# A change to a kernel

A Trainium2 kernel in raw Bass. Each change is traced through the code before it is run; then its result is given, and at the end why.

## The inputs

From the reference program:

~~~python
D_MODEL = 1024
BATCH = 1
SEQ = 512
DEPTH = 2
GRID_W = 64
CTX_LEN = 256
EPS = 1e-6
NEG_INF = -1e30
NA_HEADS = 8
NA_HEAD_DIM = 64
NA_WIDTH = NA_HEADS * NA_HEAD_DIM
NA_WIN_ROWS = 8
NA_WIN_COLS = 16
NA_COL_BLOCK = 16
NA_KEY_COLS = 32
SG_GROUPS = 4
SG_GROUP_DIM = 128
SG_WIDTH = SG_GROUPS * SG_GROUP_DIM
SG_CHUNK = 128
MLA_HEADS = 8
MLA_Q_RANK = 256
MLA_KV_RANK = 128
MLA_NOPE_DIM = 64
MLA_ROPE_DIM = 32
MLA_V_DIM = 64
MLA_QK_DIM = MLA_NOPE_DIM + MLA_ROPE_DIM
MLA_BLOCK = 128
ROPE_BASE = 10000.0
N_BRANCHES = 3
BRANCH_WIDTH = 512
PEER_HEADS = 8
PEER_KEYS = 128
PEER_EXPERTS = PEER_KEYS * PEER_KEYS
PEER_QUERY_DIM = 256
PEER_HALF = PEER_QUERY_DIM // 2
PEER_TOPK = 16
PEER_TOKEN_BLOCK = 128
IN_COLS = 3 * NA_WIDTH + MLA_Q_RANK + MLA_KV_RANK + MLA_ROPE_DIM + 2 * SG_WIDTH + N_BRANCHES * D_MODEL
kernel_name = "hybrid_na_sgmlp_mla_peer_diffusion_block"
~~~

The reference program's inputs, by name, type and shape:

~~~text
x: float32 [1, 512, 1024]
c: float32 [1, 1024]
ctx: float32 [1, 256, 1024]
c_ctx: float32 [1024]
w_mod: float32 [2, 1024, 6144]
b_mod: float32 [2, 6144]
g_norm1: float32 [2, 1024]
w_in: float32 [2, 1024, 6048]
na_g_q: float32 [2, 64]
na_g_k: float32 [2, 64]
na_rpb: float32 [2, 8, 15, 31]
sg_g: float32 [2, 512]
sg_w: float32 [2, 4, 128, 128]
sg_b: float32 [2, 4, 128]
mla_g_cq: float32 [2, 256]
mla_w_uq: float32 [2, 256, 768]
mla_g_ckv: float32 [2, 128]
mla_w_uk: float32 [2, 128, 512]
mla_w_uv: float32 [2, 128, 512]
mla_g_qn: float32 [2, 64]
mla_g_qr: float32 [2, 32]
mla_g_kn: float32 [2, 64]
mla_g_kr: float32 [2, 32]
w_branch: float32 [2, 3, 512, 1024]
w_out: float32 [2, 1024, 1024]
g_norm2: float32 [2, 1024]
peer_w_q: float32 [2, 1024, 2048]
peer_k1: float32 [2, 128, 128]
peer_k2: float32 [2, 128, 128]
peer_u: float32 [2, 16384, 1024]
peer_v: float32 [2, 16384, 1024]
~~~

## The kernel

This version passes the check below. Parts that the changes do not touch are left out, as marked.

~~~python
import concourse.bass as bass
from concourse import mybir
from contextlib import ExitStack
import numpy as np
P = 128
D, SEQ, CTX, LAYERS = 1024, 512, 256, 2
T = CTX + SEQ
N = 256
DK = D // P
EPS = 1e-6
GRID_W, ROWS = 64, SEQ // 64
HEADS, HD = 8, 64
NA_W = HEADS * HD
WIN_R, WIN_C = 8, 16
Q_RANK, KV_RANK, ROPE, QK = 256, 128, 32, 96
SG_W, GROUPS = 512, 4
C_Q, C_K, C_V = 0, NA_W, 2 * NA_W
C_CQ = 3 * NA_W
C_CKV = C_CQ + Q_RANK
C_KR = C_CKV + KV_RANK
C_U = C_KR + ROPE
C_SV = C_U + SG_W
C_GATE = C_SV + SG_W
PH, PK, TOPK, NEXP = 8, 128, 16, 128 * 128
NEG = -3.0e38
GELU_C = 0.7978845608028654
W_SLOTS, W_LEN = 5, 1024
U_RING, V_RING, IDX_RING, DG_RING = 6, 4, 22, 8
DIAG_LEAD, SUM_LAG = 2, 11
PAIRS = 8
CTX_S, A_S, B_S = 0, 1, 2
SEL_KV, SEL_CQ, SEL_64, SEL_QK = 32, 64, 96, 128
RUN = 128
def constants():
    f = np.float32
    ident = np.eye(P, dtype=f)
    ones = np.full((P, 1), 1.0 / D, f)
    rot = np.zeros((P, ROPE), f)
    for j in range(16):
        rot[80 + j, j] = -1.0
        rot[64 + j, 16 + j] = 1.0
    t = np.arange(SEQ)
    nf = ROPE // 4
    inv = (np.float32(10000.0) ** (-np.arange(nf, dtype=f) / np.float32(nf))).astype(f)
    ang = np.concatenate([(t // GRID_W).astype(f)[:, None] * inv, (t % GRID_W).astype(f)[:, None] * inv], -1)
    cs = np.zeros((P, 2, SEQ), f)
    for a in (64, 80):
        cs[a:a + 16, 0] = np.cos(ang).T
        cs[a:a + 16, 1] = np.sin(ang).T
    iota = np.tile(np.arange(16, dtype=f)[None, :], (P, 1))
    fold = np.zeros((P, 2), f)
    for g in range(4):
        fold[32 * g, 0] = fold[32 * g + 1, 1] = 1.0
    half = np.zeros((P, 64), f)
    half[np.arange(P), np.arange(P) % 64] = 1.0
    sel = np.zeros((P, 160), f)
    sel[:, SEL_KV] = 1.0 / KV_RANK
    sel[:, SEL_CQ] = 1.0 / Q_RANK
    sel[:64, SEL_64] = sel[64:, SEL_64 + 1] = 1.0 / 64
    sel[:64, SEL_QK] = 1.0 / 64
    sel[64:96, SEL_QK + 1] = 1.0 / 32
    return np.concatenate([ident, ones, rot, cs.reshape(P, -1), iota.reshape(P, -1), fold, half,
                           sel], axis=1)
N_CONST = P + 1 + ROPE + 2 * SEQ + 16 + 2 + 64 + 160
def program(nc, x, ctx_in, na_bias, sg_w, sg_b, peer_u, peer_v, w_mod, w_q, w_k, w_v, w_cq, w_ckv, w_kr, w_uq, w_uk,
            w_u, w_sv, w_gate, w_branch, w_out, w_pq, peer_k, cond, columns, const, out):
    F, U32 = mybir.dt.float32, mybir.dt.uint32
    ALU, ACT, AX = mybir.AluOpType, mybir.ActivationFunctionType, mybir.AxisListType
    u_rows = peer_u.rearrange("l e d -> (l e) d")
    v_rows = peer_v.rearrange("l e d -> (l e) d")
    with ExitStack() as stack:
        def sb(name, shape, dt=F):
            return stack.enter_context(nc.sbuf_tensor(name, shape, dt))[tuple(slice(None) for _ in shape)]
        def sem(name):
            return stack.enter_context(nc.semaphore(name))
        X = sb("X", [P, DK, T])
        consts = sb("consts", [P, N_CONST])
        ident = consts[:, 0:P]
        ones = consts[:, P:P + 1].broadcast_to([P, P])
        rot = consts[:, P + 1:P + 1 + ROPE]
        o = P + 1 + ROPE
        cosT = consts[:, o:o + SEQ]
        sinT = consts[:, o + SEQ:o + 2 * SEQ]
        o += 2 * SEQ
        iota16 = consts[:, o:o + 16].unsqueeze(1).broadcast_to([P, 16, 16])
        fold = consts[:, o + 16:o + 18]
        half_id = consts[:, o + 18:o + 82]
        o += 82
        sel = consts[:, o:o + 160]
        smalls = sb("smalls", [P, LAYERS, 76])
        modraw = [smalls[:, l, 0:48] for l in range(LAYERS)]
        gain_of = [smalls[:, l, 48:76] for l in range(LAYERS)]
        modcs = sb("modc", [P, LAYERS, 48, 2])
        modc_of = [modcs[:, l] for l in range(LAYERS)]
# ... lines 95 to 108 left out
        kT = sb("kT", [P, 2, PK])
        scores = sb("scores", [P, 2, 16, PK])
        h2T = sb("h2T", [P, DK, N])
        h2cur = sb("h2cur", [P, 2, D])
        ub = sb("ub", [P, U_RING, D])
        vb = sb("vb", [P, V_RING, D])
        modrow = sb("modrow", [P, N])
        cS = sb("cS", [P, DK, 32])
        cT = vb[:, 0, 768:784].rearrange("p (k n) -> p k n", k=DK)
        tokout = sb("tokout", [P, DK, P])
        topv = sb("topv", [P, 2, 16])
        topi = sb("topi", [P, 2, 16], U32)
        topif = sb("topif", [P, 2, 16])
        cand = sb("cand", [P, 256])
        cwk = sb("cwk", [P, 256])
        wk, oh = cwk[:, 0:PK], cwk.rearrange("p (k j) -> p k j", k=16)
# ... lines 125 to 133 left out
        R_LEN = 16640
        region = sb("region", [P, R_LEN])
        def at(off, n):
            assert off + n <= R_LEN
            return region[:, off:off + n]
        def at3(off, a, n):
            return at(off, a * n).rearrange("p (a n) -> p a n", a=a)
# ... lines 141 to 151 left out
        E = 11776
        bias = at3(E, 2, 512)
        pr = at3(E + 1024, 3, 768)
        ptr = at3(E + 3328, 2, 768)
        sqn = at3(E, DK, N)
        rn_mg = at(E + 4352, N)
        rn_of = [rn_keep[:, 0, :], rn_keep[:, 0, :], rn_keep[:, 1, :]]
        sq = at3(E + 2304, 3, N)
        rs = at(E + 3072, N)
        rtmp = at(E + 3328, N)
        sig, prod = at3(E, 3, N), at3(E + 768, 2, N)
        vg = at3(E + 1280, 2, 512)
        sgtmp = at3(E + 2304, 2, 512)
        bsb = at3(E + 3328, 4, P)
        qr = at3(E + 3840, 2, N)
        banks = stack.enter_context(nc.psum_tensor("banks", [P, 8, 512], F))
        bank_full = [sem(f"bank_full{b}") for b in range(8)]
        bank_free = [sem(f"bank_free{b}") for b in range(8)]
        w_full = [sem(f"w_full{s}") for s in range(W_SLOTS)]
        w_done = sem("w_done")
        const_in = sem("const_in")
        x_in = sem("x_in")
        c_in = sem("c_in")
        c_done = sem("c_done")
        cs_zero = sem("cs_zero")
        eps_ready = sem("eps_ready")
        small_in = sem("small_in")
        gs_done = sem("gs_done")
        modrow_ready = sem("modrow_ready")
        nsq_ready = sem("nsq_ready")
        xn_ready = sem("xn_ready")
# ... lines 183 to 202 left out
        v_used = sem("v_used")
# ... lines 204 to 211 left out
        acc_copied = sem("acc_copied")
        misc_full = sem("misc_full")
        misc_free = sem("misc_free")
        out_in = sem("out_in")
        ACC, MISC = (0, 1), 2
        RING = (3, 4, 5, 6, 7)
        def bank(b):
            return banks[:, b, :]
        loads, load_at, released = [], {}, {}
        def add_load(name, src):
            load_at[name] = len(loads)
            loads.append((name, src))
# ... lines 224 to 226 left out
        TILES = [(0, 2), (0, 3), (0, 4), (0, 5), (0, 0), (0, 1), (1, 2), (1, 3), (1, 4), (1, 5)]
        tile_no = {lt: n for n, lt in enumerate(TILES)}
        def topk_step():
            u, part = divmod(bgs["front"], 7)
            assert part < 6 or bgs["a"] >= PAIRS * (u - IDX_RING + 1)
            bgs["front"] += 1
            plan.append(("topk", u, part) if part < 4 else ((("gnorm", u), ("relay", u), ("index", u))[part - 4]))
        def misc_clear():
            if bgs["front"] % 7 == 6:
                topk_step()
# ... lines 237 to 270 left out
        def emit(step, cost=0.0):
            plan.append(step)
            pace["cost"] += cost
            if pace["steps"] is None or not pace["marks"]:
                return
            step_cost = pace["steps"][len(pace["marks"]) - 1]
            pace["owed"] += cost
            while pace["owed"] >= step_cost:
                pace["owed"] -= step_cost
                if not bg_step():
                    pace["owed"] = 0.0
        def mark():
            pace["marks"].append(pace["cost"])
        def until_tail(tile):
            while pace["steps"] is not None and bgs["a"] < PAIRS * PH * (tile + 1):
                bg_step()
        def until_front(tile):
            while pace["steps"] is not None and bgs["d"] <= PAIRS * PH * tile:
                bg_step()
            while pace["steps"] is not None and bgs["front"] < 7 * PH * (tile + 1):
                topk_step()
        fences = [0]
        def fence():
            fences[0] += 1
            emit(("fence", fences[0]))
        mods = []
        def some_mods(n):
            for _ in range(n):
                if mods:
                    l, c = mods.pop(0)
                    for hf in range(2):
                        add_load((l, "mod", c, hf), w_mod[l, c, hf])
                    if c not in (0, 8):
                        emit(("modt", l, c - 1), 0.4)
                    emit(("modr", l, c), 1.2)
                    if c in (7, 23):
                        emit(("modt", l, c), 0.4)
                        emit(("gains", l, 0 if c == 7 else 1))
        def item(key, raws, p0, p1, picks, row, spread, gains, dest, rope=None, load=None):
            return dict(key=key, raws=raws, p0=p0, p1=p1, pick=picks, row=row, spread=spread, gain=gains, dest=dest,
                        rope=rope, load=load)
# ... lines 312 to 330 left out
        def cq_items(l, s, dst, row):
            return [item((l, s, "cq", a), [("h", DK, P)], 0, P, [(SEL_CQ, 0, P)], row, [(0, P, row)], [G_CQ + a],
                         dst[:, a, :], load=((l, s, "cq", a), w_cq[l, a])) for a in range(2)]
        def kq_stage(l, s, queries):
            t0 = N * s
            again = 1 if l == 0 and s == CTX_S and queries else 0
            emit(("norm", l, s, "kq" if s or queries else "kc"), 6.0)
            emit(("h_wait", "kq"))
            loc = t0 - CTX
            kdst = nakc if s == 0 else nakl[:, :, loc:loc + N]
            items = []
            for what, g, dst, src in ((("q", G_Q, naq[s], w_q), ("k", G_K, kdst, w_k)) if queries else (("k", G_K, kdst, w_k),)):
                for ch in range(4):
                    r = len(items) * 2
                    items.append(item((l, s, what, ch, again), [("h", DK, P)], 0, P, [(SEL_64, 0, P)], r,
                                      [(0, 64, r), (64, P, r + 1)], [g], dst[:, ch, :],
                                      load=((l, s, what, ch, again), src[l, ch])))
            r = len(items) * 2
            items.append(item((l, s, "ckv", again), [("h", DK, P)], 0, P, [(SEL_KV, 0, P)], r, [(0, P, r)], [G_CKV],
                              ckvT[:, t0:t0 + N], load=((l, s, "ckv", again), w_ckv[l, 0])))
            items.append(item((l, s, "kr", again), [("h", DK, ROPE)], 64, 96, [(SEL_QK, 64, 96)], r, [(64, 96, r + 1)], [G_KR],
                              krT[64:96, t0:t0 + N], rope=krT[64:96, t0:t0 + N] if s else None,
                              load=((l, s, "kr", again), w_kr[l, 0])))
            if queries and s != B_S:
                items.extend(cq_items(l, s, cq_keep, 20))
            name = ("kq", s, again)
            batches[(l, name)] = items
            def values():
                for c in range(4):
                    add_load((l, s, "v", c, again), w_v[l, c])
                emit(("values", l, s, again), 14.0)
                some_mods(4)
            run_batch(l, s, name, items, 3.9, values)
# ... lines 364 to 381 left out
        def na_stage(l, segments):
            units = []
            for s in segments:
                for t in (0, 1):
                    for h in range(HEADS):
                        p0, ch = 64 * (h % 2), h // 2
                        rows, cols = slice(p0, p0 + 64), slice(64 * h, 64 * h + 64)
                        un = dict(key=(l, s, "na", t, h), q=naq[s][rows, ch, t * P:(t + 1) * P], po=p0,
                                  dest=aT[s][rows, ch, t * P:(t + 1) * P], bias=None)
                        if s:
                            un["k"] = [(nakl[rows, ch, :], 512), (nakc[rows, ch, :], 256)]
                            un["v"] = [vnal[:, a, cols] for a in range(4)] + [vnac[:, a, cols] for a in range(2)]
                            un["bias"] = len(bias_order)
                            bias_order.append((fences[0], un["key"], na_bias[l, h, 2 * (s - 1) + t]))
                        else:
                            un["k"] = [(nakc[rows, ch, :], 256)]
                            un["v"] = [vnac[:, a, cols] for a in range(2)]
                        units.append(un)
            units_of[(l, segments[0], "na")] = units
            run_units(l, segments[0], "na", units, 5.4 if segments[0] else 2.6, lambda i: some_mods(1))
        def mla_stage(l, s):
            km, vm, qm = (km_l, vm_l, qm_l) if s else (km_c, vm_c, qm_c)
            t0, nk = N * s, (T if s else N)
            emit(("kr_rows", l, s))
            if s == B_S:
                emit(("renorm", l, s, "mla"), 0.5)
                emit(("h_wait", "mla"))
                name = ("cq", s)
                batches[(l, name)] = cq_items(l, s, cqT_b, 0)
                run_batch(l, s, name, batches[(l, name)], 3.9)
            for grp in range(2):
                add_load((l, s, "uq", grp), w_uq[l, grp])
                add_load((l, s, "uk", grp), w_uk[l, grp])
                items, r = [], 0
                for hh in range(4):
                    items.append(item((l, s, "mq", grp, hh), [("cq", 2, QK, hh * QK, 4 * QK)], 0, QK, [(SEL_QK, 0, QK)], r,
                                      [(0, 64, r), (64, 96, r + 1)], [G_QQ], qm[0:QK, hh, :],
                                      rope=qm[64:96, hh, :] if s else None, load=((l, s, "uq", grp), None)))
                    r += 2
                for hh in range(4):
                    for k0 in range(0, nk, N):
                        items.append(item((l, s, "mk", grp, hh, k0), [("ckv", k0, 64, hh * 64)], 0, 64, [(SEL_64, 0, 64)], r,
                                          [(0, 64, r)], [G_KN], km[0:64, hh, k0:k0 + N], load=((l, s, "uk", grp), None)))
                        r += 1
                assert r <= 32
                name = ("hd", s, grp)
                batches[(l, name)] = items
                def values(grp=grp):
                    for m in range(nk // N):
                        emit(("vm", l, s, grp, m), 1.0)
                run_batch(l, s, name, items, 1.4, values)
                units = []
                for t in (0, 1):
                    for hh in range(4):
                        h = 4 * grp + hh
                        p0 = 64 * (h % 2)
                        cols = slice(64 * hh, 64 * hh + 64)
                        ks = [(km[0:QK, hh, 0:512], 512), (km[0:QK, hh, 512:768], 256)] if s else [(km[0:QK, hh, 0:N], N)]
                        units.append(dict(key=(l, s, "mla", t, h), q=qm[0:QK, hh, t * P:(t + 1) * P], po=p0, k=ks, bias=None,
                                          v=[vm[:, a, cols] for a in range(nk // P)],
                                          dest=mT[p0:p0 + 64, h // 2, t * P:(t + 1) * P]))
                units_of[(l, s, ("mla", grp))] = units
                run_units(l, s, ("mla", grp), units, 5.4 if s else 2.6, lambda i: some_mods(1) if i % 2 else None)
# ... lines 445 to 484 left out
                    emit(("sc", l, s, cc - 1), 0.8)
                if cc == 2:
                    mark()
                if cc and cc % 2 == 0:
                    bgs["avail"] += 1
            bgs["avail"] += PH
        def layer_tail(l, s):
            mla_stage(l, s)
            fence()
            if l == 0 and s == CTX_S:
                mods.extend((1, c) for c in range(24))
            merge_stage(l, s)
            query_stage(l, s)
            fence()
        def schedule(steps):
            for a in (plan, loads, pace["marks"], bias_order, mods):
                a.clear()
            for a in (load_at, batches, units_of, bsb_no):
                a.clear()
            fences[0] = 0
            pace.update(owed=0.0, cost=0.0, steps=steps)
            bgs.update(avail=0, front=0, d=0, g=0, a=0, rate=1)
            mods.extend((0, c) for c in range(8))
            some_mods(8)
            mods.extend((0, c) for c in range(8, 24))
            kq_stage(0, CTX_S, False)
            fence()
            for l in range(LAYERS):
                for s in (A_S, B_S):
                    if l:
                        until_tail(tile_no[(0, 2 * s + 1)])
                    kq_stage(l, s, True)
                    fence()
                if l:
                    mark()
                    until_tail(tile_no[(0, 1)])
                    kq_stage(l, CTX_S, False)
                    fence()
                na_stage(l, (A_S, B_S))
                fence()
                layer_tail(l, A_S)
                layer_tail(l, B_S)
                if l == 0:
                    kq_stage(0, CTX_S, True)
                    fence()
                    na_stage(0, (CTX_S,))
                    fence()
                    layer_tail(0, CTX_S)
            while steps is not None and bg_step():
                pass
        schedule(None)
        marks = pace["marks"] + [pace["cost"]]
        schedule([(b - a) / RUN for a, b in zip(marks, marks[1:])])
        jobs = {}
        misc_no = {}
        block = stack.enter_context(nc.Block())
        def whole(eng, key):
            b, turn = jobs[key]
            eng.wait_ge(bank_full[b], turn + 1)
            return bank(b)
        def emptied(eng, key):
            b, turn = jobs[key]
            eng.wait_ge(bank_free[b], turn + 1)
        def frees(ins, key):
            ins.then_inc(bank_free[jobs[key][0]], 1)
        def w_value(name):
            n = ring_no[name]
            return n % W_SLOTS, 16 * (n // W_SLOTS + 1)
        ring_names = [name for name, _ in loads if name[0] != "bias"]
        ring_no = {name: n for n, name in enumerate(ring_names)}
        def fence_wait(eng, n):
            eng.drain().then_inc(stage_end, 1)
            eng.wait_ge(stage_end, 3 * n)
# ... lines 558 to 560 left out
        def _(pe):
# ... lines 562 to 565 left out
            def fill(key):
                b = RING[cnt["job"] % len(RING)]
                cnt["job"] += 1
                if b == cnt["held"]:
                    b = RING[cnt["job"] % len(RING)]
                    cnt["job"] += 1
                jobs[key] = (b, used[b])
                if used[b]:
                    pe.wait_ge(bank_free[b], used[b])
                used[b] += 1
                return bank(b)
            def fills(ins, key):
                ins.then_inc(bank_full[jobs[key][0]], 1)
            def weights(name):
                s, v = w_value(name)
                pe.wait_ge(w_full[s], v)
                return wring[:, s, :]
            def last_by_bank(name, key):
                released[name] = (bank_full[jobs[key][0]], jobs[key][1] + 1)
            def last_by_count(name, ins):
                cnt["wd"] += 1
                ins.then_inc(w_done, 1)
                released[name] = (w_done, cnt["wd"])
            def feature(key, load, src, terms=DK, step=P, wo=0, release=True):
                bk = fill(key)
                w = weights(load)
                for k in range(terms):
                    ins = nc.tensor.matmul(bk[:, 0:N], w[:, k * step + wo:k * step + wo + P], src[:, k, :],
                                           start=(k == 0), stop=(k == terms - 1))
                fills(ins, key)
                if release:
                    last_by_bank(load, key)
# ... lines 598 to 614 left out
            def misc_job(kind):
                m = cnt["misc"]
                cnt["misc"] += 1
                misc_no[kind] = m
                if m:
                    pe.wait_ge(misc_free, m)
                return bank(MISC)
            pe.wait_ge(const_in, 16)
            pe.wait_ge(c_done, 1)
            for step in plan:
                op = step[0]
                if op == "modr":
                    _, l, n = step
                    key = (l, "modr", n)
                    bk = fill(key)
                    for hf in range(2):
                        name = (l, "mod", n, hf)
                        w = weights(name)
                        for g in range(4):
                            k = 4 * hf + g
                            ins = nc.tensor.matmul(bk[32 * g:32 * g + 32, 0:256], cS[:, k, :], w[:, g * 256:(g + 1) * 256],
                                                   start=(hf == 0), stop=(hf == 1), tile_position=(0, 32 * g))
                        if hf == 0:
                            last_by_count(name, ins)
                    fills(ins, key)
                    last_by_bank((l, "mod", n, 1), key)
                elif op == "modt":
                    _, l, n = step
                    key = (l, "modt", n)
                    bk = fill(key)
                    cnt["mod"] += 1
                    pe.wait_ge(modrow_ready, cnt["mod"])
                    for a in range(2):
                        ins = nc.tensor.matmul(bk[:, 2 * a:2 * a + 2], modrow[:, a * P:(a + 1) * P], fold,
                                               start=True, stop=True)
                    fills(ins, key)
                elif op == "norm":
                    key = step
                    bk = fill(key)
                    cnt["nsq"] += 1
                    pe.wait_ge(nsq_ready, cnt["nsq"])
                    for k in range(DK):
                        ins = nc.tensor.matmul(bk[:, 0:N], ones, sqn[:, k, :], start=(k == 0), stop=(k == DK - 1))
                    fills(ins, key)
                elif op == "h_wait":
                    cnt["h"] += 1
                    pe.wait_ge(h_ready, cnt["h"])
                    h_src[0] = hT_of[step[1]]
                elif op == "raw":
# ... lines 664 to 691 left out
                elif op == "stat":
# ... lines 693 to 695 left out
                    cnt["sq"] += 1
                    pe.wait_ge(sq_ready, cnt["sq"])
                    which, q0, q1 = it["pick"][0]
                    off = which - it["row"]
# ... lines 700 to 826 left out
                elif op == "fence":
                    fence_wait(pe, step[1])
                elif op == "head":
                    tile = step[1]
                    tt = tile % 2
                    for g in range(2):
                        for hf in range(2):
                            bk = misc_job(("head", tile, g, hf))
                            for j in range(4):
                                tok = tt * P + 64 * g
                                for r in range(2):
                                    ins = nc.tensor.matmul(bk[64 * r:64 * r + 64, j * P:(j + 1) * P],
                                                           h2T[:, 4 * hf + j, tok:tok + 64], ident, start=True, stop=True,
                                                           tile_position=(0, 64 * r))
                            ins.then_inc(misc_full, 1)
                elif op == "relay":
                    u = step[1]
                    bk = misc_job(("relay", u))
                    pe.wait_ge(vals_ready, u + 1)
                    pairs = vals[:, u % 2, :].rearrange("p (q r) -> p q r", r=2)
                    for g in range(2):
                        for r in range(2):
                            ins = nc.tensor.matmul(bk[64 * r:64 * r + 64, 16 * g:16 * g + 16], ident[:, 64 * g:64 * g + 64],
                                                   pairs[:, :, r], start=True, stop=True, tile_position=(0, 64 * r))
                    ins.then_inc(misc_full, 1)
                elif op == "sum":
                    _, u, r = step
# ... lines 854 to 856 left out
                    if first and tile:
                        pe.wait_ge(acc_copied, 2 * tile)
                    pe.wait_ge(diag_ready, 2 * p + 2)
                    for g in range(2):
                        n = 2 * p + g
                        pe.wait_ge(v_full[n % V_RING], 16 * (n // V_RING + 1))
                    for a in range(2):
                        for g in range(2):
                            n = 2 * p + g
                            ins = nc.tensor.matmul(bank(ACC[a])[64 * g:64 * g + 64, :], dg[:, n % DG_RING, :],
                                                   vb[:, n % V_RING, a * 512:(a + 1) * 512], start=first, stop=last,
                                                   tile_position=(0, 64 * g), skip_group_check=True)
                    ins.then_inc(v_used, 1)
                elif op == "tail":
                    tile = step[1]
                    pe.wait_ge(acc_copied, 2 * tile + 2)
                    for hf in range(2):
                        bk = misc_job(("tail", tile, hf))
                        for j in range(4):
                            ins = nc.tensor.transpose(bk[:, j * P:(j + 1) * P], tokout[:, 4 * hf + j, :], ident)
                        ins.then_inc(misc_full, 1)
        @block.scalar
        def _(act):
            chain = [0]
            cnt = dict(mod=0, xn=0, neg=0, sgt=0, sgv=0, sigs=0, gs=0)
            last_spread, last_tail = [None], [None]
            t_hist, o_hist, sig_hist, mod_keys = [], [], [], []
            def link(ins):
                chain[0] += 1
                ins.then_inc(act_chain, 1)
                act.wait_ge(act_chain, chain[0])
            act.wait_ge(c_in, 16)
            act.wait_ge(cs_zero, 1)
            link(nc.scalar.activation(cS[:, :, 0:2], cT[:, :, :], ACT.Sigmoid))
            act.wait_ge(x_in, 16 * 3)
            act.wait_ge(eps_ready, 1)
            act.wait_ge(small_in, 16)
            act.wait_ge(const_in, 16)
            for step in plan:
                op = step[0]
                if op == "modr":
                    _, l, n = step
                    key = (l, "modr", n)
                    bk = whole(act, key)
                    if mod_keys:
                        whole(act, mod_keys[-1])
                    frees(nc.scalar.activation(modrow, bk[:, 0:256], ACT.Copy), key)
                    emptied(act, key)
                    act.sem_inc(modrow_ready, 1)
                    mod_keys.append((l, "modt", n))
                    cnt["mod"] += 1
                elif op in ("norm", "renorm"):
                    _, l, s, kind = step
                    t0 = N * s
                    if op == "norm":
                        if kind == "n2":
                            emptied(act, (l, s, "out", 7))
                        elif l:
                            act.wait_ge(misc_free, misc_no[("tail", tile_no[(0, 2 * s + 1)], 1)] + 1)
                        nc.scalar.activation(sqn, X[:, :, t0:t0 + N], ACT.Square).then_inc(nsq_ready, 1)
                        bk = whole(act, step)
# ... lines 918 to 1041 left out
                elif op == "topk" and step[2] == 2:
                    u = step[1]
                    act.wait_ge(best_ready, u + 1)
                    if u >= 2:
                        act.wait_ge(misc_full, misc_no[("relay", u - 2)] + 1)
                    nc.scalar.activation(vals[:, u % 2, 16:32], best, ACT.Exp, bias=nbest,
                                         accum_out=gsum[:, u % 2:u % 2 + 1]).then_inc(gate_exp, 1)
                elif op == "head":
                    tile = step[1]
                    if tile:
                        act.wait_ge(u_used, 128 * tile)
                    for g in range(2):
                        for hf in range(2):
                            act.wait_ge(misc_full, misc_no[("head", tile, g, hf)] + 1)
                            nc.scalar.activation(h2cur[:, g, 512 * hf:512 * hf + 512], bank(MISC),
                                                 ACT.Copy).then_inc(misc_free, 1)
                elif op == "gelu":
                    u = step[1]
                    act.wait_ge(z_ready, u + 1)
                    nc.scalar.activation(tanh[:, u % 2, :], zarg[:, u % 2, :], ACT.Tanh).then_inc(tanh_ready, 1)
                elif op == "diag":
# ... lines 1063 to 1066 left out
                    if p >= DG_RING // 2:
                        act.wait_ge(v_used, p - DG_RING // 2 + 1)
                    for g in range(2):
                        n = 2 * p + g
                        j = 2 * r + g
                        nc.scalar.activation(dg[:, n % DG_RING, :], half_id, ACT.Copy,
                                             scale=wgt[:, u % 2, j:j + 1]).then_inc(diag_ready, 1)
                elif op == "tail":
                    tile = step[1]
                    act.wait_ge(v_used, 64 * (tile + 1))
                    if last_tail[0] is not None:
                        act.wait_ge(misc_full, misc_no[("tail", last_tail[0], 1)] + 1)
                    last_tail[0] = tile
                    for a in range(2):
                        nc.scalar.activation(tokout[:, 4 * a:4 * a + 4, :], bank(ACC[a]).rearrange("p (k q) -> p k q", k=4),
                                             ACT.Copy).then_inc(acc_copied, 1)
        @block.vector
        def _(dve):
            chain = [0]
            cnt = dict(sc=0, bias=0, sgt=0, sigs=0, gexp=0, kt=0)
            t_hist = []
            def link(ins):
                chain[0] += 1
                ins.then_inc(dve_chain, 1)
                dve.wait_ge(dve_chain, chain[0])
            def topk_part(u, part):
# ... lines 1093 to 1102 left out
                elif part == 2:
# ... lines 1104 to 1112 left out
                    link(nc.vector.max(best[:, 8:16], cwk))
                    nc.vector.tensor_scalar(nbest, best[:, 0:1], -1.0, None, ALU.mult).then_inc(best_ready, 1)
                    link(nc.vector.max_index(pos[:, 8:16], best[:, 8:16], cwk))
                else:
# ... lines 1117 to 1122 left out
                        link(nc.vector.tensor_tensor(oh, oh, topif[:, a, :].unsqueeze(1).broadcast_to([P, 16, 16]), ALU.mult))
                        link(nc.vector.tensor_reduce(expert[:, a, :], oh, axis=AX.X, op=ALU.add))
                    link(nc.vector.scalar_tensor_tensor(out=vals[:, u % 2, 0:16], in0=expert[:, 0, :], scalar=float(PK),
                                                        in1=expert[:, 1, :], op0=ALU.mult, op1=ALU.add))
            dve.wait_ge(c_in, 16)
            dve.wait_ge(act_chain, 1)
            nc.vector.tensor_tensor(cS[:, :, 0:2], cS[:, :, 0:2], cT[:, :, :], ALU.mult).then_inc(c_done, 1)
            dve.wait_ge(small_in, 16)
            for l in range(LAYERS):
                for g, f in ((G_Q, 0.125), (G_QQ, float(QK) ** -0.5)):
                    link(nc.vector.tensor_scalar(gain_of[l][:, g:g + 1], gain_of[l][:, g:g + 1], f, None, ALU.mult))
            dve.wait_ge(const_in, 16)
            dve.wait_ge(x_in, 16 * 3)
            for step in plan:
# ... lines 1137 to 1155 left out
                elif op in ("norm", "renorm"):
# ... lines 1157 to 1162 left out
                    for k in range(DK):
                        nc.vector.tensor_tensor(hT_of[kind][:, k, :], X[:, k, t0:t0 + N], rn, ALU.mult).then_inc(xn_ready, 1)
                elif op == "root":
                    _, l, name = step
# ... lines 1167 to 1198 left out
                        link(nc.vector.tensor_reduce(st[:, 0:1], whole(dve, un["key"] + ("s", 1))[:, 0:256], axis=AX.X,
                                                     op=ALU.max, negate=True))
# ... lines 1201 to 1209 left out
                        nc.vector.tensor_reduce(st[:, 2:3], whole(dve, un["key"] + ("s", 0))[:, 0:N], axis=AX.X, op=ALU.max,
                                                negate=True).then_inc(neg_max, 1)
                    else:
                        for a, (_, w) in enumerate(un["k"]):
                            ins = nc.vector.tensor_reduce(st[:, a:a + 1], whole(dve, un["key"] + ("s", a))[:, 0:w], axis=AX.X,
                                                          op=ALU.max, negate=True)
# ... lines 1216 to 1294 left out
                elif op == "index":
# ... lines 1296 to 1299 left out
                    if u >= IDX_RING:
                        dve.wait_ge(v_used, PAIRS * (u - IDX_RING + 1))
                    src = bank(MISC)[:, 0:32].rearrange("p (g q c) -> p g q c", g=2, q=2)
                    nc.vector.tensor_scalar(idx[:, u % IDX_RING, :].rearrange("p (c g) -> p g c", g=2), src[:, :, 0, :],
# ... lines 1304 to 1306 left out
                elif op == "dots":
                    _, u, r = step
                    if r == 0 and u % PH == 0:
                        dve.wait_ge(misc_free, misc_no[("head", u // PH, 1, 1)] + 1)
                    for g in range(2):
                        j = 2 * r + g
                        n = TOPK * u + j
                        dve.wait_ge(u_full[n % U_RING], 16 * (n // U_RING + 1))
                        nc.vector.tensor_tensor_reduce(out=ub[:, n % U_RING, :], in0=ub[:, n % U_RING, :], in1=h2cur[:, g, :],
                                                       scale=1.0, scalar=0.0, op0=ALU.mult, op1=ALU.add,
                                                       accum_out=dots[:, u % 2, j:j + 1]).then_inc(u_used, 1)
                elif op == "gelu":
# ... lines 1319 to 1322 left out
                    link(nc.vector.tensor_scalar(z, z, 0.044715 * GELU_C, GELU_C, ALU.mult, ALU.add))
                    nc.vector.tensor_tensor(z, z, d, ALU.mult).then_inc(z_ready, 1)
                elif op == "wgt":
                    u = step[1]
                    d, w = dots[:, u % 2, :], wgt[:, u % 2, :]
                    dve.wait_ge(tanh_ready, u + 1)
                    if u >= 2:
                        dve.wait_ge(v_used, PAIRS * (u - 1))
                    link(nc.vector.scalar_tensor_tensor(out=w, in0=tanh[:, u % 2, :], scalar=1.0, in1=d, op0=ALU.add,
                                                        op1=ALU.mult))
                    nc.vector.scalar_tensor_tensor(out=w, in0=w, scalar=0.5, in1=gate[:, u % IDX_RING, :], op0=ALU.mult,
                                                   op1=ALU.mult).then_inc(wgt_ready, 1)
                elif op == "tail":
                    tile = step[1]
                    l, t = TILES[tile]
                    strm = 1 if t < 2 else 0
                    for hf in range(2):
                        dve.wait_ge(misc_full, misc_no[("tail", tile, hf)] + 1)
                        for j in range(4):
                            k = 4 * hf + j
                            xx = X[:, k, t * P:(t + 1) * P]
                            ins = nc.vector.scalar_tensor_tensor(out=xx, in0=bank(MISC)[:, j * P:(j + 1) * P],
                                                                 scalar=modc_of[l][:, 40 + k, strm:strm + 1], in1=xx,
                                                                 op0=ALU.mult, op1=ALU.add)
                        ins.then_inc(misc_free, 1)
        @block.gpsimd
        def _(pool):
            pool.memset(epsc[:, :], EPS).then_inc(eps_ready, 1)
            pool.memset(cS[:, :, :], 0.0).then_inc(cs_zero, 1)
            for step in plan:
                op = step[0]
                if op == "dots":
                    _, u, r = step
                    if r == 0:
                        pool.wait_ge(idx_ready, u + 1)
                    for g in range(2):
                        j = 2 * r + g
                        n = TOPK * u + j
                        if n >= U_RING:
                            pool.wait_ge(u_used, n - U_RING + 1)
                        pool.indirect_dma_start(ub[:, n % U_RING, :], None, u_rows,
                                                bass.IndirectOffsetOnAxis(ap=idx[:, u % IDX_RING, j:j + 1], axis=0)
                                                ).then_inc(u_full[n % U_RING], 16)
                elif op == "sum":
                    _, u, r = step
                    p = PAIRS * u + r
                    if p >= 2:
                        pool.wait_ge(v_used, p - 1)
                    for g in range(2):
                        j = 2 * r + g
                        n = TOPK * u + j
                        pool.indirect_dma_start(vb[:, n % V_RING, :], None, v_rows,
                                                bass.IndirectOffsetOnAxis(ap=idx[:, u % IDX_RING, j:j + 1], axis=0)
                                                ).then_inc(v_full[n % V_RING], 16)
        @block.sync
        def _(sp):
            sp.dma_start(consts[:, :], const).then_inc(const_in, 16)
            sp.dma_start(cT[:, :, :], cond).then_inc(c_in, 16)
            sp.dma_start(smalls[:, :, :], columns).then_inc(small_in, 16)
            sp.dma_start(X[:, :, 0:CTX], ctx_in).then_inc(x_in, 16)
            sp.dma_start(X[:, :, CTX:CTX + N], x[:, :, 0:N]).then_inc(x_in, 16)
            sp.dma_start(X[:, :, CTX + N:T], x[:, :, N:SEQ]).then_inc(x_in, 16)
            kt_done = 0
            for name, src in loads:
                if name[0] == "bias":
                    nb = name[1]
                    fence_no, _, rows = bias_order[nb]
                    if nb % 32 == 0:
                        sp.wait_ge(stage_end, 3 * fence_no)
                    if nb >= 2:
                        b, turn = jobs[bias_order[nb - 2][1] + ("s", 0)]
                        sp.wait_ge(bank_free[b], turn + 1)
                    sp.dma_start(bias[:, nb % 2, :], rows).then_inc(bias_in[nb % 2], 16)
                    continue
                if name[-1] == "sgw":
                    sp.wait_ge(stage_end, 3 * bsb_no[(name[0], name[1])][1])
                    sp.dma_start(bsb, sg_b[name[0]:name[0] + 1].rearrange("l g q -> l (g q)").broadcast_to([P, GROUPS * P])
                                 .rearrange("p (g q) -> p g q", g=GROUPS)).then_inc(bsb_in, 16)
                if name[2:] == ("pq", 0) and name[0] == kt_done:
                    if kt_done:
                        b, turn = jobs[(kt_done - 1, CTX_S, "sc", 15)]
                        sp.wait_ge(bank_full[b], turn + 1)
                    sp.dma_start(kT[:, :, :], peer_k[kt_done]).then_inc(kt_in, 16)
                    kt_done += 1
                n = ring_no[name]
                if n >= W_SLOTS:
                    done, value = released[ring_names[n - W_SLOTS]]
                    sp.wait_ge(done, value)
                sp.dma_start(wring[:, n % W_SLOTS, 0:src.shape[1]], src).then_inc(w_full[n % W_SLOTS], 16)
            for s in (A_S, B_S):
                sp.wait_ge(misc_free, misc_no[("tail", tile_no[(1, 2 * s + 1)], 1)] + 1)
                sp.dma_start(out[:, :, N * (s - 1):N * s], X[:, :, N * s:N * (s + 1)]).then_inc(out_in, 16)
            sp.wait_ge(out_in, 32)
_DIRECT = ['x', 'ctx', 'na_rpb', 'sg_w', 'sg_b', 'peer_u', 'peer_v']
def tiled(w, rows, cols):
    w = np.asarray(w)
    lead, (k, n) = w.shape[:-2], w.shape[-2:]
    z = len(lead)
    a = w.reshape(lead + (k // rows, rows // P, P, n // cols, cols))
    a = a.transpose(tuple(range(z)) + (z + 3, z, z + 2, z + 1, z + 4))
    return a.reshape(lead + (n // cols, k // rows, P, (rows // P) * cols))
def bias_layout(rpb):
    pad = np.pad(np.asarray(rpb), ((0, 0), (0, 0), (0, 0), (0, 1)), constant_values=-1e30)
    q, k = np.arange(SEQ), np.arange(SEQ)
    row = (k // GRID_W)[None, :] - (q // GRID_W)[:, None] + WIN_R - 1
    qc, kc = (q % GRID_W)[:, None], (k % GRID_W)[None, :]
    start = np.clip(qc - WIN_C // 2, 0, GRID_W - WIN_C)
    col = np.where((kc >= start) & (kc < start + WIN_C), kc - qc + WIN_C - 1, 2 * WIN_C - 1)
    a = pad[:, :, row, col]
    return a.reshape(a.shape[0], a.shape[1], SEQ // P, P, SEQ)
def as_columns(inputs):
    def chunks(name):
        a = np.asarray(inputs[name])
        return a.reshape(LAYERS, -1, P).transpose(0, 2, 1)
    def stacked(*names):
        rows = [np.asarray(inputs[n]) if n else np.zeros((LAYERS, 64), np.float32) for n in names]
        a = np.concatenate(rows, axis=1)
        return np.pad(a, ((0, 0), (0, P - a.shape[1])))[:, :, None]
    return np.concatenate([chunks('b_mod'), chunks('g_norm1'), chunks('g_norm2'), stacked('na_g_q', 'na_g_q'),
                           stacked('na_g_k', 'na_g_k'), chunks('sg_g'), chunks('mla_g_cq'), chunks('mla_g_ckv'),
                           stacked('mla_g_qn', 'mla_g_qr'), stacked('mla_g_kn'), stacked(None, 'mla_g_kr'),
                           ], axis=2)
def kernel(**inputs):
# ... lines 1446 to 1451 left out
    def feed(name, a):
        a = _np.ascontiguousarray(a)
        arrays[name] = a
        args.append(nc.dram_tensor(name, a.shape, _mybir.dt.from_np(a.dtype), kind="ExternalInput").ap())
# ... lines 1456 to 1465 left out
    def by_chunk(a, rows, cols):
        return tiled(a, rows, cols)
# ... lines 1468 to 1489 left out
    args.append(nc.dram_tensor("out_0_dram", (P, D // P, SEQ), _mybir.dt.float32, kind="ExternalOutput").ap())
# ... lines 1491 to 1495 left out
~~~

## The check

Each version is built for the chip and then run in the instruction-level simulator with its race detector on. The run must end, and the outputs must be finite and agree with the reference within bounds. A version can fail by a data race, a semaphore race, a deadlock, NaN or inf, wrong values, a read of memory that it has not written, or a refusal by the build. The simulator fills memory that was never written with NaN and refuses most reads of bytes that still belong to an earlier tile. The race detector takes semaphore waits and drains, with what follows from them, as order. Queue order serves between TensorE's matmuls and transposes, except in the row-tile case below; on another engine it does not order a compute instruction's write after an earlier compute instruction's read, whatever the distance. It also counts as data races, when nothing orders them, two engines on one PSUM bank and 32-partition quadrant, reads included; two matmuls from different row tiles of one tiling mode into one bank and quadrant; and two Pool instructions in which different Q7 cores both read or both write the same 16 partitions, the cores being counted from each operand's start partition. A wait on an engine's compute instruction covers its earlier compute instructions. Most reads of SBUF or PSUM bytes last written under another tensor's name are refused, padding included.

## Change 1, to the kernel above

~~~diff
--- before.py
+++ after.py
@@ -24,13 +24,13 @@
 PH, PK, TOPK, NEXP = 8, 128, 16, 128 * 128
 NEG = -3.0e38
 GELU_C = 0.7978845608028654
-W_SLOTS, W_LEN = 5, 1024
-U_RING, V_RING, IDX_RING, DG_RING = 6, 4, 22, 8
+W_SLOTS, W_LEN = 4, 1024
+U_RING, V_RING, IDX_RING, DG_RING = 6, 6, 21, 8
 DIAG_LEAD, SUM_LAG = 2, 11
 PAIRS = 8
 CTX_S, A_S, B_S = 0, 1, 2
 SEL_KV, SEL_CQ, SEL_64, SEL_QK = 32, 64, 96, 128
-RUN = 128
+RUN, QUERY_STEP = 120, 4.3
 def constants():
     f = np.float32
     ident = np.eye(P, dtype=f)
@@ -112,10 +112,9 @@
         h2cur = sb("h2cur", [P, 2, D])
         ub = sb("ub", [P, U_RING, D])
         vb = sb("vb", [P, V_RING, D])
-        modrow = sb("modrow", [P, N])
-        cS = sb("cS", [P, DK, 32])
-        cT = vb[:, 0, 768:784].rearrange("p (k n) -> p k n", k=DK)
-        tokout = sb("tokout", [P, DK, P])
+        cT = sb("cT", [P, DK, 2])
+        cS = sb("cS", [P, DK, 2])
+        tokout = sb("tokout", [P, 4, P])
         topv = sb("topv", [P, 2, 16])
         topi = sb("topi", [P, 2, 16], U32)
         topif = sb("topif", [P, 2, 16])
@@ -155,6 +154,7 @@
         ptr = at3(E + 3328, 2, 768)
         sqn = at3(E, DK, N)
         rn_mg = at(E + 4352, N)
+        modrow_of = [vb[:, 0, 0:N], at(E + 4608, N)]
         rn_of = [rn_keep[:, 0, :], rn_keep[:, 0, :], rn_keep[:, 1, :]]
         sq = at3(E + 2304, 3, N)
         rs = at(E + 3072, N)
@@ -173,7 +173,6 @@
         x_in = sem("x_in")
         c_in = sem("c_in")
         c_done = sem("c_done")
-        cs_zero = sem("cs_zero")
         eps_ready = sem("eps_ready")
         small_in = sem("small_in")
         gs_done = sem("gs_done")
@@ -488,6 +487,7 @@
                 if cc and cc % 2 == 0:
                     bgs["avail"] += 1
             bgs["avail"] += PH
+            mark()
         def layer_tail(l, s):
             mla_stage(l, s)
             fence()
@@ -518,6 +518,7 @@
                 if l:
                     mark()
                     until_tail(tile_no[(0, 1)])
+                    mark()
                     kq_stage(l, CTX_S, False)
                     fence()
                 na_stage(l, (A_S, B_S))
@@ -534,7 +535,11 @@
                 pass
         schedule(None)
         marks = pace["marks"] + [pace["cost"]]
-        schedule([(b - a) / RUN for a, b in zip(marks, marks[1:])])
+        steps = []
+        for n in range(0, len(marks) - 1, 2):
+            here, query_end, run_end = (marks + marks[-1:])[n:n + 3]
+            steps += [QUERY_STEP, (run_end - query_end) / (RUN - (query_end - here) / QUERY_STEP) + 1e-3]
+        schedule(steps)
         jobs = {}
         misc_no = {}
         block = stack.enter_context(nc.Block())
@@ -632,7 +637,7 @@
                         w = weights(name)
                         for g in range(4):
                             k = 4 * hf + g
-                            ins = nc.tensor.matmul(bk[32 * g:32 * g + 32, 0:256], cS[:, k, :], w[:, g * 256:(g + 1) * 256],
+                            ins = nc.tensor.matmul(bk[32 * g:32 * g + 2, 0:256], cS[:, k, :], w[:, g * 256:(g + 1) * 256],
                                                    start=(hf == 0), stop=(hf == 1), tile_position=(0, 32 * g))
                         if hf == 0:
                             last_by_count(name, ins)
@@ -645,7 +650,7 @@
                     cnt["mod"] += 1
                     pe.wait_ge(modrow_ready, cnt["mod"])
                     for a in range(2):
-                        ins = nc.tensor.matmul(bk[:, 2 * a:2 * a + 2], modrow[:, a * P:(a + 1) * P], fold,
+                        ins = nc.tensor.matmul(bk[:, 2 * a:2 * a + 2], modrow_of[l][:, a * P:(a + 1) * P], fold,
                                                start=True, stop=True)
                     fills(ins, key)
                 elif op == "norm":
@@ -869,11 +874,11 @@
                     ins.then_inc(v_used, 1)
                 elif op == "tail":
                     tile = step[1]
-                    pe.wait_ge(acc_copied, 2 * tile + 2)
                     for hf in range(2):
+                        pe.wait_ge(acc_copied, 2 * tile + hf + 1)
                         bk = misc_job(("tail", tile, hf))
                         for j in range(4):
-                            ins = nc.tensor.transpose(bk[:, j * P:(j + 1) * P], tokout[:, 4 * hf + j, :], ident)
+                            ins = nc.tensor.transpose(bk[:, j * P:(j + 1) * P], tokout[:, j, :], ident)
                         ins.then_inc(misc_full, 1)
         @block.scalar
         def _(act):
@@ -886,8 +891,7 @@
                 ins.then_inc(act_chain, 1)
                 act.wait_ge(act_chain, chain[0])
             act.wait_ge(c_in, 16)
-            act.wait_ge(cs_zero, 1)
-            link(nc.scalar.activation(cS[:, :, 0:2], cT[:, :, :], ACT.Sigmoid))
+            link(nc.scalar.activation(cS[:, :, :], cT[:, :, :], ACT.Sigmoid))
             act.wait_ge(x_in, 16 * 3)
             act.wait_ge(eps_ready, 1)
             act.wait_ge(small_in, 16)
@@ -900,7 +904,12 @@
                     bk = whole(act, key)
                     if mod_keys:
                         whole(act, mod_keys[-1])
-                    frees(nc.scalar.activation(modrow, bk[:, 0:256], ACT.Copy), key)
+                    if n == 0:
+                        link(nc.scalar.activation(modrow_of[l], consts[:, 0:N], ACT.Copy, scale=0.0))
+                    for g in range(4):
+                        rows = slice(32 * g, 32 * g + 2)
+                        ins = nc.scalar.activation(modrow_of[l][rows, :], bk[rows, 0:256], ACT.Copy)
+                    frees(ins, key)
                     emptied(act, key)
                     act.sem_inc(modrow_ready, 1)
                     mod_keys.append((l, "modt", n))
@@ -1078,7 +1087,9 @@
                         act.wait_ge(misc_full, misc_no[("tail", last_tail[0], 1)] + 1)
                     last_tail[0] = tile
                     for a in range(2):
-                        nc.scalar.activation(tokout[:, 4 * a:4 * a + 4, :], bank(ACC[a]).rearrange("p (k q) -> p k q", k=4),
+                        if a:
+                            act.wait_ge(misc_full, misc_no[("tail", tile, 0)] + 1)
+                        nc.scalar.activation(tokout, bank(ACC[a]).rearrange("p (k q) -> p k q", k=4),
                                              ACT.Copy).then_inc(acc_copied, 1)
         @block.vector
         def _(dve):
@@ -1126,7 +1137,7 @@
                                                         in1=expert[:, 1, :], op0=ALU.mult, op1=ALU.add))
             dve.wait_ge(c_in, 16)
             dve.wait_ge(act_chain, 1)
-            nc.vector.tensor_tensor(cS[:, :, 0:2], cS[:, :, 0:2], cT[:, :, :], ALU.mult).then_inc(c_done, 1)
+            nc.vector.tensor_tensor(cS[:, :, :], cS[:, :, :], cT[:, :, :], ALU.mult).then_inc(c_done, 1)
             dve.wait_ge(small_in, 16)
             for l in range(LAYERS):
                 for g, f in ((G_Q, 0.125), (G_QQ, float(QK) ** -0.5)):
@@ -1348,7 +1359,6 @@
         @block.gpsimd
         def _(pool):
             pool.memset(epsc[:, :], EPS).then_inc(eps_ready, 1)
-            pool.memset(cS[:, :, :], 0.0).then_inc(cs_zero, 1)
             for step in plan:
                 op = step[0]
                 if op == "dots":
@@ -1366,8 +1376,8 @@
                 elif op == "sum":
                     _, u, r = step
                     p = PAIRS * u + r
-                    if p >= 2:
-                        pool.wait_ge(v_used, p - 1)
+                    if p >= V_RING // 2:
+                        pool.wait_ge(v_used, p - V_RING // 2 + 1)
                     for g in range(2):
                         j = 2 * r + g
                         n = TOPK * u + j
~~~

### Trace

1. Hunks in order.
- Constants: `W_SLOTS` 5→4, `V_RING` 4→6, `IDX_RING` 22→21, `RUN` 120, `QUERY_STEP` new.
- SBUF: `modrow` removed; `cT`, `cS` become [P, 8, 2] tensors; `tokout` [P, 4, P].
- `modrow_of`: layer 0 in `vb[:, 0, 0:256]`, layer 1 at `E + 4608`.
- `cs_zero` removed.
- A `mark()` at the end of `query_stage` and one after `until_tail`; `steps` built in pairs.
- PE `modr` writes 2 partitions per quadrant; `modt` reads `modrow_of[l]`; `tail` waits on `acc_copied` per half.
- ACT: sigmoid on all of `cS`; `modr` zeroes `modrow_of[l]` at n == 0 and copies four 2-row strips; `tail` gains a `misc_full` wait.
- DVE: multiply on all of `cS`.
- Pool: memset of `cS` removed; `sum` wait follows `V_RING`.

2. Space, bytes per partition. Added: `vb` +8192, `cT` +64, `cS` 64. Removed: `wring` 4096, `modrow` 1024, old `cS` 1024, `tokout` 2048, and one slot of the `IDX_RING` buffers. The net is about +128 before the ring slot, which is small growth. `at(E + 4608, 256)` ends at 11776 + 4864 = 16640 = `R_LEN`, so the assert holds. `rn_mg` ends at E + 4608 and `ptr` at E + 3328 + 1536 = E + 4864.

3. The `ptr` range from step 2 is E + 3328..E + 4864, and `modrow_of[1]` is E + 4608..E + 4864. It is the last 256 columns of `ptr[:, 1, :]`, columns 512..768. Are both live at once?
- `mods.extend((1, c) ...)` comes in `layer_tail(0, CTX_S)` after `mla_stage` and its `fence()`.
- Attention units, which use `ptr`, next run in `na_stage(1, (A_S, B_S))`.
- The three `kq_stage(1, ...)` calls each call `some_mods(4)`, which takes at most 12 of the 24. The rest must be taken by `merge_stage` and `query_stage` of (0, CTX_S), or they fall to `na_stage`'s `some_mods(1)`.
- `merge_stage` and `query_stage` are left out, so it cannot be seen how many they take.
- A printed bound exists: `("gains", 1, 0)` follows c == 7, and the norm of `kq_stage(1, A_S)` is emitted before that stage's `values()`. So at least 8 are taken earlier.
- With only 8 taken earlier, 8 + 12 = 20 and four would land in `na_stage(1)`, where latent units have 768 keys and fill `ptr[:, 1, 512:768]`. With 12 or more taken, all finish before the fence that precedes `na_stage`. `modt` for c = 23 is emitted with `modr` 23, so nothing trails.
The overlap is real in address. Whether it is real in time is not settled by the printed lines.

4. Earlier users of those bytes. The zeroing at (1, n = 0) is an ACT write after the fence that closes `mla_stage(0, CTX_S)`. `fence_wait` drains and waits for `3 * n`, which orders it after the `ptr` accesses of PE and ACT. The merge-stage views end at `qr` (E + 4352) and `rn_mg` (E + 4608), clear of `modrow_of[1]`. All are views of `region`, so no other tensor name is involved.

5. `modrow_of[0]` against the V gathers into `vb[:, 0, :]`. Layer 0 mods: 8 at the start, 4 in each of three `kq_stage` calls, giving 20, then 4 in the first units of `na_stage(0)`. `bgs["avail"]` first rises in `query_stage(0, A_S)`, much later. The first Pool gather waits through `idx_ready` ≥ 1 on the earlier `dots` step, or on DVE work that follows several fences after the last `modt`. The passing code kept `cT` in the same slot, but the closing facts here are those fences and the `idx_ready` wait. The order of `dots` before `sum` lies in `bg_step`, which is left out.

6. `modr` and `modt` data. The matmul has lhsT `cS[:, k, :]` [128, 2] and output partitions 32g..32g+2 at `tile_position=(0, 32 * g)`. The Trainium skill, TensorE: Matmul & The Clock Gate, requires the column tile to equal the output's start partition, and it does. The four groups sit in different quadrants of one bank, and the Trainium skill, PSUM — Partial Sum Buffer, says groups in different quadrants are independent. hf = 0 starts each group and hf = 1 adds. ACT reads only `bk[rows, 0:256]`, the written partitions, with input and output starting at 0, 32, 64, 96. `modt` contracts all 128 partitions of `modrow_of[l]` with `fold`. The strips leave the other rows unwritten, but the n == 0 zeroing covers them. Its source `consts[:, 0:256]` is finite and covered by `act.wait_ge(const_in, 16)`.

7. Ordering around `modr`. The zero write is `link`ed before the strip copies. The strips are disjoint, and `frees` on the last plus `emptied` cover all four before `sem_inc(modrow_ready)`. The overwrite after `modt` n−1 is guarded by `whole(act, mod_keys[-1])`. In the plan, `modt` c−1 precedes `modr` c. For (1, 0), `mod_keys[-1]` is (0, modt, 23), long since filled. The extra `link` raises `act_chain`, while DVE's `wait_ge(act_chain, 1)` still means the sigmoid, the first increment.

8. Removed memset and `cs_zero`. `cS` is fully written by the sigmoid after `c_in`, then multiplied by DVE, and PE waits on `c_done`. `cT` is fully written by its DMA. Pool loses no wait.

9. `tail`, tile 0. ACT waits `v_used` ≥ 64, copies ACC0 to `tokout`, and `acc_copied` becomes 1. PE waits ≥ 1, transposes and raises `misc_full`. ACT waits for ("tail", 0, 0) and copies ACC1, so the count is 2. PE waits ≥ 2, then `misc_free` from DVE's hf = 0, which needs only `misc_full`. There is no cycle. Tile 1 a = 0 waits ("tail", 0, 1) through `last_tail`. Tile 9 waits 19 and 20. The `sum` wait `2 * tile` still means both copies. `misc_no` is filled while PE is traced first. Column k = 4·hf + j matches ACC[hf].

10. V ring. p = 0, 1, 2 fill slots 0..5 with no wait. p = 3 writes n = 6, 7 into slots 0, 1, waiting `v_used` ≥ 1, which is PE's sum for p = 0. p = 639 waits ≥ 637, covering p = 636, whose n = 1272, 1273 map to slots 0, 1, as do n = 1278, 1279. PE's wait 16·(n // 6 + 1) is per slot with one DMA in flight, so no two gathers share a count.

11. Weight ring with 4 slots. Load n waits for release of n − 4. The `mla_stage` items hold `uq` and `uk` together, which is two. `values` adds four `v` loads, and if the step needs all four together, 4 slots just suffice. That step and `merge_stage` are left out. `modr` releases each half in turn.

12. Pacing. Marks: five `query_stage` calls × 2, plus two at l = 1, give 12, plus the total gives 13. n = 0..10 yields 12 steps, and the highest index is 11. For the pair around `until_tail`, `query_end - here` = 0, so the divisor is 120. Each step carries + 1e-3, so the `while` ends. The assert in `topk_step` with `IDX_RING` 21 depends on `bg_step`, which is left out; DVE's `index` wait scales with the ring.

13. Weighing. No printed line gives a certain fault. The riskiest new access is `modrow_of[1]` over the tail of `ptr`. It is closed at the front by the `fence()` ahead of `mods.extend((1, c) ...)`, and at the back by the fence before `na_stage(1)`, provided the mods are used up by then. A race there ranks first among the possible faults, followed by the pacing assert or a deadlock on the smaller rings. On the printed lines the version is expected to pass.

Verdict before the run: it passes the check (chance of passing: 62 in 100).

### Result

The version passed the check. It also gave the right result on a Trainium2 chip.

## Why change 1 passed

A near version failed with a data race:

~~~text
PsumBankConflict: PSUM bank conflict (core 0): PE WRITE(banks) and the earlier PE WRITE(banks) both use PSUM bank 4, partitions 0-31, and nothing orders them: the earlier instruction is PE instruction #9 and engine PE is only synchronized with PE instructions through #8. PSUM collision: two Tensor Engine matmuls from different row tiles (stationary operands at SBUF partitions 0 and 32, tiling mode 32x128) write the same PSUM bank quadrant (partitions 0-127 and 0-127) without ordering. The PE array runs different row tiles of one tiling mode concurrently; on trn2 this is NRT error 1004 (PSUM_COLLISION) at 4 or more fp32 columns per matmul and silently wrong sums at 1-2 columns.
[cut]
~~~

From that version to this one (the hunks that bear on the fault; 2 others are left out):

~~~diff
--- before.py
+++ after.py
@@ -49,4 +49,7 @@
         cs[a:a + 16, 1] = np.sin(ang).T
     iota = np.tile(np.arange(16, dtype=f)[None, :], (P, 1))
+    fold = np.zeros((P, 2), f)
+    for g in range(4):
+        fold[32 * g, 0] = fold[32 * g + 1, 1] = 1.0
     half = np.zeros((P, 64), f)
     half[np.arange(P), np.arange(P) % 64] = 1.0
@@ -647,8 +651,6 @@
                     pe.wait_ge(modrow_ready, cnt["mod"])
                     for a in range(2):
-                        for g in range(4):
-                            ins = nc.tensor.matmul(bk[:, 2 * a:2 * a + 2], modrow_of[l][32 * g:32 * g + 2, a * P:(a + 1) * P],
-                                                   ident[32 * g:32 * g + 2, 32 * g:32 * g + 2], start=(g == 0), stop=(g == 3),
-                                                   tile_position=(32 * g, 0))
+                        ins = nc.tensor.matmul(bk[:, 2 * a:2 * a + 2], modrow_of[l][:, a * P:(a + 1) * P], fold,
+                                               start=True, stop=True)
                     fills(ins, key)
                 elif op == "norm":
@@ -903,4 +905,6 @@
                     if mod_keys:
                         whole(act, mod_keys[-1])
+                    if n == 0:
+                        link(nc.scalar.activation(modrow_of[l], consts[:, 0:N], ACT.Copy, scale=0.0))
                     for g in range(4):
                         rows = slice(32 * g, 32 * g + 2)
~~~

The most fragile place is the hand-off from `modr` to `modt`. The change narrows the `modr` output to `bk[32 * g:32 * g + 2, 0:256]`, and ScalarE copies only 4 × 2 = 8 rows of `modrow_of[l]`. `modt` still contracts all 128 partitions against `fold`, one matmul per `a` with no `tile_position`, so only one row tile writes that bank. The other 120 rows are defined by `link(nc.scalar.activation(modrow_of[l], consts[:, 0:N], ACT.Copy, scale=0.0))` at `n == 0`. No run that drops that line alone is shown.

The near version avoided the unwritten rows with four matmuls per `a`, at `tile_position=(32 * g, 0)`, accumulating into `bk[:, 2 * a:2 * a + 2]`. The message reports stationary operands at SBUF partitions 0 and 32 writing bank 4 unordered. That fits g = 0 and g = 1 of the first `modt`: `modr` issues 2 × 4 = 8 matmuls into `RING[0]` = 3, and `modt` takes bank 4. It is likely that pair, since the printed part of the message names no source line, though bank 4 and instruction #9 both fit.

The deciding rule comes from the message: different row tiles of one tiling mode run concurrently, so queue order does not order their writes to one bank quadrant. The Trainium skill, PSUM — Partial Sum Buffer, agrees: error 1004 at 4 or more fp32 columns, silently wrong sums at 1-2. These outputs have 2 columns. No chip run of the near version is shown.

The trace in hindsight. Step 6 decided it: it showed `modt` contracting all 128 partitions with `fold` and the `n == 0` zeroing covering the unwritten rows; step 7 closed its ordering. It did not raise the row-tile rule that broke the near version. One sentence of step 12 is false: only the second step of each pair carries `+ 1e-3`, while the first is the constant `QUERY_STEP` = 4.3. The verdict did not depend on it. Step 3 left open whether layer 1 mods overlap `ptr` in time, resting on the left-out `merge_stage` and `query_stage`; the race detector reported no race there. Its bound of 8 was inferred from plan order. Step 5 rested on `bg_step`, step 11 on the left-out `values` step, and step 12 on `bg_step` for the assert. The run ending settles the doubts about the 4-slot weight ring and `IDX_RING` 21.

To carry over. When a change narrows a matmul output to a few rows per quadrant and a later matmul sums those rows, check that the later matmul is either one full-partition contraction over rows all written beforehand, or that matmuls from different row tiles of one tiling mode do not write the same PSUM bank and quadrant without a wait or an explicit drain between them.
